# A change to a kernel

A Trainium2 kernel in raw Bass. Each change is traced through the code before it is run; then its result is given, and at the end why.

## The inputs

From the reference program:

~~~python
D_MODEL = 2048
BATCH = 1
SEQ = 256
DEPTH = 1
DEC_BATCH = 1
DEC_SEQ = 64
PAST_LEN = 256
CHUNK = 64
N_HEADS = 8
QK_NOPE = 128
ROPE_DIM = 64
V_DIM = 128
Q_LORA = 512
KV_LORA = 512
ATTN_W = N_HEADS * V_DIM
CONV_CH = D_MODEL - ATTN_W
D_MIX = ATTN_W + CONV_CH
CONV_W = 3
D_IN = Q_LORA + KV_LORA + ROPE_DIM + 3 * CONV_CH
IN_SPLITS = (Q_LORA, Q_LORA + KV_LORA, Q_LORA + KV_LORA + ROPE_DIM,
             Q_LORA + KV_LORA + ROPE_DIM + CONV_CH, Q_LORA + KV_LORA + ROPE_DIM + 2 * CONV_CH)
N_GROUPS = 4
EXPERTS_PER_GROUP = 8
N_EXPERTS = N_GROUPS * EXPERTS_PER_GROUP
TOP_K = 2
D_FF_EXPERT = 512
MOE_BLOCK = 128
QBLK = 128
ROPE_THETA = 10000.0
EPS = 1e-6
ATTN_SCALE = (QK_NOPE + ROPE_DIM) ** -0.5
kernel_name = 'hymba_mla_shortconv_hiermoe_stream_step'
~~~

The reference program's inputs, by name, type and shape:

~~~text
x_prompt: float32 [1, 256, 2048]
x_sample: float32 [1, 64, 2048]
cache_kv_latent: float32 [1, 1, 256, 512]
cache_k_rope: float32 [1, 1, 256, 64]
state_conv: float32 [1, 1, 2, 1024]
norm_mix: float32 [1, 2048]
w_in: float32 [1, 2048, 4160]
norm_q: float32 [1, 512]
w_uq: float32 [1, 512, 1536]
norm_kv: float32 [1, 512]
w_uk: float32 [1, 512, 8, 128]
w_uv: float32 [1, 512, 8, 128]
conv_w: float32 [1, 3, 1024]
norm_attn_out: float32 [1, 1024]
norm_conv_out: float32 [1, 1024]
w_o: float32 [1, 2048, 2048]
norm_ffn: float32 [1, 2048]
w_router_group: float32 [1, 2048, 4]
b_router_group: float32 [1, 4]
w_router_expert: float32 [1, 2048, 4, 8]
b_router_expert: float32 [1, 4, 8]
w_gate: float32 [1, 32, 2048, 512]
w_up: float32 [1, 32, 2048, 512]
w_down: float32 [1, 32, 512, 2048]
norm_final: float32 [2048]
~~~

## The kernel

This version passes the check below. Parts that the changes do not touch are left out, as marked.

~~~python
from contextlib import ExitStack
import concourse.bass as bass
from concourse import mybir
F32 = mybir.dt.float32
F32R = mybir.dt.float32r
I32 = mybir.dt.int32
U32 = mybir.dt.uint32
ALU = mybir.AluOpType
ACT = mybir.ActivationFunctionType
AX = mybir.AxisListType.X
P = 128
D = 2048
SEQ, DEC, PAST = 256, 64, 256
T = SEQ + DEC
TILES = ((0, 128), (128, 128), (256, 64))
# ... lines 16 to 22 left out
KC = D // P
LC = QL // P
KEYS = T + PAST
G, EPG = 4, 8
NE = G * EPG
FF = 512
B = 32
MAXB = -(-T // B)
EPS = 1e-6
SCALE = float(QKD) ** -0.5
SLOTS = 6
SLOT = 4096
RB = 6
SSQ_BANK, ACC_BANK = 6, 7
NEG = -3.0e38
C_ID, C_ROT, C_TRI, C_DUP, C_DROT = 0, 128, 256, 384, 512
C_FOLD, C_THR, C_IOTA, C_COS = 640, 704, 704 + MAXB, 704 + MAXB + P
C_SIN = C_COS + T
C_ALL = C_SIN + T
P_MIX, P_Q, P_KV, P_CONV, P_AO, P_CO, P_ST = 0, 16, 20, 24, 48, 56, 64
P_ALL = 80
# ... lines 44 to 46 left out
def slot_of_item(n):
    return n % SPLIT_SLOTS if n < W_PAIR else n % SLOTS
def projections():
    p = [(f"cq{m}", W_CQ + m // 2, P * (m % 2), P) for m in range(LC)]
    p += [(f"ckv{m}", W_KV + m // 2, P * (m % 2), P) for m in range(LC)]
    p += [("kr", W_KR, 0, ROPE)]
    for j in range(NCH // 2):
        p += [(f"{name}{2 * j + i}", W_CONV + 3 * j + k, P * i, P) for k, name in enumerate("ChB") for i in range(2)]
    return p
# ... lines 56 to 62 stand in the diff
        jobs += [(f"C{2 * j + k}", "act") for k in range(2)]
        jobs += [(f"h{2 * j + k}", "dve") for k in range(2)]
        jobs += [(f"B{2 * j + k}", "dve") for k in range(2)]
        if j == 0:
            jobs += [("okv0", "act"), ("okv1", "act"), ("okv2", "act"), ("okr", "act")]
    jobs += [(f"V{t}_{v}", "act") for t in range(5) for v in range(2)]
    jobs += [("ulast", "act")]
# ... lines 70 to 86 left out
def trunk_layer_kernel(nc: bass.Bass, a):
    jobs = psum_jobs()
    job_index = {name: i for i, (name, _) in enumerate(jobs)}
    drain_count = {}
    for name, engine in jobs:
        drain_count[name] = 1 + sum(1 for n, e in jobs[:job_index[name]] if e == engine)
    splits = projections()
    split_index = {name: u for u, (name, _, _, _) in enumerate(splits)}
    with ExitStack() as ctx:
        def sb(name, shape, dt=F32):
            return ctx.enter_context(nc.sbuf_tensor(name, shape, dt))
        def sem(name):
            return ctx.enter_context(nc.semaphore(name))
# ... lines 100 to 109 left out
        xT_lo = nc.alloc_sbuf_tensor_at("xT_lo", [P, KC, T], F32R, offset=hreg_at)
        xT_hi = nc.alloc_sbuf_tensor_at("xT_hi", [P, KC, T], F32R, offset=hreg_at + 4 * 3 * D)
# ... lines 112 to 115 left out
        const = sb("const", [P, C_ALL])
        par = sb("par", [P, P_ALL])
        ones = sb("ones", [P, P])
        work = sb("work", [P, 5160])
        small = sb("small", [P, 64])
        tables = sb("tables", [1, 3, NE], I32)
        ps = ctx.enter_context(nc.psum_tensor("ps", [P, 8, 512], F32))
# ... lines 123 to 127 left out
        xT_raw = work[:, 3456:4480].rearrange("p (b c t) -> p b c t", b=2, c=4)
# ... lines 129 to 142 left out
        eps_col = small[:, 62:63]
# ... lines 144 to 148 left out
        par_rows = work[0:P_ALL, 1280:1280 + P]
# ... lines 150 to 162 left out
        brow = cq[:, :, :].rearrange("p c t -> p (c t)")[:, 576:612]
# ... lines 164 to 168 left out
        hsum, hsd, hrs = (work[:, w0 + 12 + 3 * k:w0 + 15 + 3 * k] for k in range(3))
        w0 += 24
        lg = work[:, w0:w0 + 24].rearrange("p (i g) -> p i g", i=3)
        le = work[:, w0 + 24:w0 + 120].rearrange("p (i e) -> p i e", i=3)
        m8 = work[:, w0 + 120:w0 + 144].rearrange("p (i e) -> p i e", i=3)
        v8 = work[:, w0 + 144:w0 + 168].rearrange("p (i e) -> p i e", i=3)
        el = work[:, w0 + 168:w0 + 192].rearrange("p (i e) -> p i e", i=3)
# ... lines 176 to 179 left out
        eid = work[:, w0 + 246:w0 + 252].rearrange("p (i k) -> p i k", i=3)
        gate = work[:, w0 + 252:w0 + 258].rearrange("p (i k) -> p i k", i=3)
        dest, rank, high, place, placex = (
            work[:, w0 + 258 + 6 * k:w0 + 264 + 6 * k].rearrange("p (i k) -> p i k", i=3) for k in range(5))
        w0 += 288
        hot = work[:, w0:w0 + 192].rearrange("p (i k e) -> p i k e", i=3, k=2)
        hot2 = work[:, w0 + 192:w0 + 288].rearrange("p (i e) -> p i e", i=3)
        slot_of = work[:, w0 + 288:w0 + 384].rearrange("p (i e) -> p i e", i=3)
        prod_flat = work[:, w0 + 384:w0 + 576]
        prod = work[:, w0 + 384:w0 + 576].rearrange("p (i k e) -> p i k e", i=3, k=2)
        cmp = work[:, w0 + 576:w0 + 576 + NE * (MAXB - 1)].rearrange("p (e j) -> p e j", e=NE)
        w0 += 576 + NE * (MAXB - 1)
        extra, xincl, xexcl = (work[:, w0 + NE * k:w0 + NE * k + NE] for k in range(3))
        w0 += 3 * NE
        i8 = sb("i8", [P, 2, 3, 8], U32)
# ... lines 195 to 202 left out
        xx = mflat[:, 4160:4672].rearrange("p (c j s) -> p c j s", c=4, j=4)
        gTx = mflat[0:B, 4672:4992]
        cqflat = cq[:, :, :].rearrange("p c t -> p (c t)")
        yx = [work[0:B, 0:512], work[0:B, 512:1024], cqflat[0:B, 0:512], cqflat[0:B, 512:1024]]
        eq = work[:, 2560:3328].rearrange("p (i k s) -> p i k s", i=3, k=2)
        pick = work[:, 3328:3712].rearrange("p (i s) -> p i s", i=3)
        pickr = work[:, 3712:4096].rearrange("p (i s) -> p i s", i=3)
        gpick = work[:, 4096:4480].rearrange("p (i s) -> p i s", i=3)
        eqx = work[:, 4480:4672].rearrange("p (i k s) -> p i k s", i=3, k=2)
# ... lines 212 to 218 stand in the diff
        drained = {"act": sem("drained_act"), "dve": sem("drained_dve")}
        s_ones = sem("s_ones")
        xT_hi_ready, xT_lo_ready = sem("xT_hi_ready"), sem("xT_lo_ready")
        w_hi_ready, w_lo_ready = sem("w_hi_ready"), sem("w_lo_ready")
        x_squared, x_rooted, x_scaled = sem("x_squared"), sem("x_rooted"), sem("x_scaled")
        ssq_full, rooted, normed = sem("ssq_full"), sem("rooted"), sem("normed")
        kr_ready, conv_squared, heads_summed = sem("kr_ready"), sem("conv_squared"), sem("heads_summed")
        sq_summed, pool_step = sem("sq_summed"), sem("pool_step")
        ulast_ready = sem("ulast_ready")
        q_ready, max_ready, p_ready = sem("q_ready"), sem("max_ready"), sem("p_ready")
        wo_half_used = sem("wo_half_used")
        s_xagain, s_router, s_gffn, s_gfin = sem("s_xagain"), sem("s_router"), sem("s_gffn"), sem("s_gfin")
        hg_ready, h_squared, logits_full = sem("hg_ready"), sem("h_squared"), sem("logits_full")
        hot_ready, route_in, route_act, route_pe = sem("hot_ready"), sem("route_in"), sem("route_act"), sem("route_pe")
# ... lines 233 to 245 stand in the diff
        s_out, s_stage, s_final = sem("s_out"), sem("s_stage"), sem("s_final")
        xp, xs = a["x_prompt"][0], a["x_sample"][0]
        x_src = (xp[0:128, :], xp[128:256, :], xs)
# ... lines 249 to 253 left out
        def bank(name):
            return ps[:, job_index[name] % RB, :]
        def full(name):
            return job_index[name] + 1
        def claim(pe, name):
            n = job_index[name] - RB
            if n >= 0:
                before, engine = jobs[n]
                pe.wait_ge(drained[engine], drain_count[before])
# ... lines 263 to 269 left out
        def w_raw(u, half):
            _, n, col, width = splits[u]
# ... lines 272 to 311 left out
        def late_loads(sp):
            sp.wait_ge(psum_full, full(f"K{H - 1}_1"))
            for i in range(4):
                v = a["w_router_group"][0].rearrange("(i p c) e -> i p c e", p=P, c=4)
                sp.dma_start(wr[:, 4 * i:4 * i + 4, 0:G], v[i]).then_inc(s_router, 16)
                v = a["w_router_expert"][0].rearrange("(i p c) g e -> i p c (g e)", p=P, c=4)
                sp.dma_start(wr[:, 4 * i:4 * i + 4, G:G + NE], v[i]).then_inc(s_router, 16)
            sp.dma_start(brow[:, 0:G], a["b_router_group"].to_broadcast([P, G])).then_inc(s_router, 16)
            sp.dma_start(brow[:, G:G + NE],
                         a["b_router_expert"].rearrange("a g e -> a (g e)").to_broadcast([P, NE])).then_inc(s_router, 16)
            sp.dma_start(gain, a["norm_ffn"].to_broadcast([P, D])).then_inc(s_gffn, 16)
            sp.wait_ge(psum_full, full(f"PV{H - 1}"))
            sp.wait_ge(s_stage, 64)
            sp.wait_ge(ssq_full, 4)
            for i, (t0, tn) in enumerate(TILES):
                sp.dma_start(xtile[0:tn, i, :], x_src[i]).then_inc(s_xagain, 16)
# ... lines 328 to 333 left out
        def wait_slot_free(sp, last):
            if last in split_index:
                sp.wait_ge(w_lo_ready, 2 * split_index[last] + 2)
            elif last.startswith("half"):
                sp.wait_ge(wo_half_used, int(last[4:]) + 1)
            else:
                sp.wait_ge(psum_full, full(last))
        block = ctx.enter_context(nc.Block())
# ... lines 342 to 350 stand in the diff
                elif n >= SPLIT_SLOTS:
                    sp.wait_ge(psum_full, full(splits[-1][0]))
                for dst, src in parts:
                    sp.dma_start(dst, src).then_inc(slot_full[slot_of_item(n)], 16)
                if n == W_O + 5:
                    late_loads(sp)
            for i in range(SLOTS):
                wait_slot_free(sp, used_by[holder[i]])
                for dst, src in expert_slot(i, a["w_gate"][0, 0], a["w_up"][0, 0], a["w_down"][0, 0]):
                    sp.dma_start(dst, src).then_inc(slot_full[i], 16)
# ... lines 361 to 369 stand in the diff
            for i, (t0, tn) in enumerate(TILES):
                sp.wait_ge(fin_ready, i + 1)
                out = a["y_prompt"][0][t0:t0 + tn, :] if i < 2 else a["y_sample"][0]
                sp.dma_start(out, xtile[0:tn, i, :]).then_inc(s_final, 16)
            sp.wait_ge(s_final, 48)
            sp.wait_ge(s_out, 64)
# ... lines 376 to 381 stand in the diff
                               a["cache_k_rope"][0, 0].rearrange("(i p) r -> p i r", p=P)).then_inc(s_cache, 16)
            steps = [0]
            for which, (squares, last) in enumerate(((sq_q, "cq3"), (sq_kv, "ckv3"))):
                pool.wait_ge(drained["act"], drain_count[last])
                for m in range(1, LC):
                    ins = pool.tensor_tensor(squares[:, 0, :], squares[:, 0, :], squares[:, m, :], ALU.add)
# ... lines 388 to 397 left out
            def running_sum(acc, count, ready, summed):
                for c in range(count):
                    ready(c)
                    src = sq[:, c % 2, :]
                    if c:
                        pool.wait_ge(summed, c)
                        ins = pool.tensor_tensor(acc, acc, src, ALU.add)
# ... lines 405 to 409 left out
            for s, name in enumerate(("conv_prompt", "conv_sample")):
# ... lines 411 to 416 left out
            pool.dma_start(gain, a["norm_final"].rearrange("(a d) -> a d", a=1).to_broadcast([P, D])).then_inc(s_gfin, 16)
        @block.tensor
        def _(pe):
# ... lines 420 to 430 stand in the diff
                        last = pe.transpose(b[:, c * tn:(c + 1) * tn], xnorm[i][0:tn, f:f + P], ident[0:tn, 0:tn])
                    last.then_inc(psum_full, 1)
            def project(name):
                b = claim(pe, name)
                u = split_index[name]
                width = splits[u][3]
# ... lines 437 to 442 stand in the diff
                    pe.matmul(out, hi, xT_lo[:, c, :], start=False, stop=False)
                    last = pe.matmul(out, lo, xT_hi[:, c, :], start=False, stop=c == KC - 1)
                last.then_inc(psum_full, 1)
# ... lines 446 to 452 stand in the diff
                project(f"ckv{m}")
                if m == 1:
                    pe.wait_ge(s_ones, 2)
                    sum_squares(sq_summed, 1, sq_q[:, 0, :], SSQ_BANK)
            project("kr")
            pe.wait_ge(s_cache, 48)
# ... lines 459 to 468 left out
            for name, col in (("krdup", C_DUP), ("krrot", C_DROT)):
                pe.matmul(claim(pe, name)[:, 0:T], const[0:ROPE, col:col + P], kraw, start=True, stop=True).then_inc(psum_full, 1)
# ... lines 471 to 575 left out
            def output(n):
                b = [claim(pe, f"wo{n}_{i}") for i in range(3)]
                for half in range(2):
# ... lines 579 to 582 left out
                    for j in range(8):
# ... lines 584 to 589 left out
                        first, final = half == 0 and j == 0, half == 1 and j == 7
# ... lines 591 to 609 left out
            def router_logits(n, i):
                tn = TILES[i][1]
                pe.wait_ge(drained["act"], drain_count[f"rt{n}_{i}"])
# ... lines 613 to 632 left out
            tri = const[:, C_TRI:C_TRI + P]
            b = ps[:, SSQ_BANK, :]
            pe.matmul(b[:, 0:32], tri, hot2[:, 0, :], start=True, stop=True)
            pe.matmul(b[:, 32:64], ones[:, :], hot2[:, 0, :], start=True, stop=False)
# ... lines 637 to 645 stand in the diff
                    for j in range(4):
                        last = pe.matmul(ps[B * j:B * (j + 1), 0, :], pk[0:tn, i, cols],
                                         xn[0:tn, i, 4 * j:4 * j + 4, :].rearrange("t c q -> t (c q)"), start=i == 0, stop=i == 2)
                last.then_inc(signal, 1)
            def gathered_T(signal):
                for c in range(4):
                    last = pe.transpose(ps[:, 1, P * c:P * (c + 1)], gsb[:, P * c:P * (c + 1)], ident)
                last.then_inc(signal, 1)
            def gates_T(src, width, signal):
                for i, (t0, tn) in enumerate(TILES):
                    last = pe.transpose(ps[0:width, 0, t0:t0 + tn], src[0:tn, i, :], ident[0:tn, 0:tn])
                last.then_inc(signal, 1)
            def gate_up(x, s):
                w = ring[:, s, :].rearrange("p (m c n) -> p m c n", m=2, c=4)
                for c in (0, 2):
                    for m in range(2):
                        for o in range(2):
                            r = B * (2 * m + o)
                            last = pe.matmul(ps[r:r + B, 2, :], x[:, c + o, s, :], w[:, m, c + o, :],
                                             start=s == 0 and c == 0, stop=s == 3 and c == 2)
                return last
            def fold(signal):
                for c in range(4):
                    last = pe.matmul(ps[:, 3, 64 * c:64 * c + 64], hsb[:, c, :], const[:, C_FOLD:C_FOLD + 64], start=True, stop=True)
                last.then_inc(signal, 1)
            def down(s):
                w = ring[:, s, :].rearrange("p (c n) -> p c n", c=2)
                for c in range(2):
                    for j in range(4):
                        last = pe.matmul(ps[B * j:B * (j + 1), 4, :], hT[:, 2 * (s - 4) + c, :], w[:, c, 512 * j:512 * j + 512],
                                         start=s == 4 and c == 0, stop=s == 5 and c == 1)
                return last
            def combine(gates, rows, full_sem, free_sem, value):
                for u in range(12):
                    i, n = u // 4, u % 4
                    t0, tn = TILES[i]
                    if u >= 3:
                        pe.wait_ge(free_sem, value(u - 2))
                    pe.matmul(ps[0:tn, 5 + u % 3, :], gates[:, t0:t0 + tn], rows[n], start=True, stop=True).then_inc(full_sem, 1)
            def extra_blocks(q, comb_before, e):
                count = pe.value_load(tables[0:1, 1, bass.ds(e, 1)], min_val=1, max_val=MAXB)
                with pe.If(count > 1):
                    before = pe.value_load(tables[0:1, 0, bass.ds(e, 1)], min_val=0, max_val=64)
                    with pe.Fori(1, count) as k:
                        x = before + k
                        pe.wait_ge(x_pick, x)
                        pe.wait_ge(gt_copied, q + 1)
                        gather(pickrx, slice(0, B), x_gathered)
# ... lines 694 to 717 stand in the diff
            gathered_T(transposed)
            pe.wait_ge(routed, 3)
            with pe.Fori(0, NE // 4) as q:
                comb_before = q * 12 + 1
                for b in range(4):
                    e = q * 4 + b
                    pe.wait_ge(xg_ready, e + 1)
                    for s in range(4):
                        pe.wait_ge(slot_full[s], e * 32 + expert_count(s))
                        gate_up(xg, s).then_inc(weights_used, 1)
                    if b == 3:
                        pe.wait_ge(pick_ready, q + 2)
                    cols = slice(B * ((b + 1) % 4), B * ((b + 1) % 4) + B)
                    if b == 1:
                        pe.wait_ge(gt_copied, q + 1)
                    gather(pickr, cols, gathered)
                    pe.wait_ge(h_copied, e + 1)
                    fold(folded)
# ... lines 736 to 741 stand in the diff
                        pe.wait_ge(slot_full[s], e * 32 + expert_count(s))
                        if s == 4 and b:
                            pe.wait_ge(y_copied, e)
                        down(s).then_inc(weights_used, 1)
# ... lines 746 to 748 left out
                drained_extra = pe.value_load(tables[0:1, 2, bass.ds(q * 4 + 3, 1)], min_val=12, max_val=12 * 64)
                pe.wait_ge(x_added, drained_extra)
                combine(gT, [yg[:, 512 * n:512 * n + 512] for n in range(4)], comb_full, comb_added, lambda v: q * 12 + (v + 1))
        @block.scalar
        def _(act):
# ... lines 754 to 767 stand in the diff
                act.wait_ge(x_squared, i + 1)
                act.activation(xsd[0:tn, i:i + 1], xss[0:tn, i:i + 1], ACT.Sqrt, bias=eps_col[0:tn, :], scale=1.0 / D).then_inc(x_rooted, 1)
            act.wait_ge(psum_full, full("par"))
            drain("par", act.copy(par[:, :], bank("par")[:, 0:P_ALL]))
            def split_hi(u):
                if u >= len(splits):
                    return
                _, n, _, width = splits[u]
                act.wait_ge(slot_full[slot_of_item(n)], slot_count(n))
                if u >= 2:
# ... lines 778 to 789 stand in the diff
                for m in range(LC):
                    split_hi(split_index[f"{name}{m}"] + 2)
                    if name == "ckv" and m == 3:
                        act.wait_ge(ssq_full, 1)
                        root_of("q", ps[:, SSQ_BANK, 0:T], QL)
                    act.wait_ge(psum_full, full(f"{name}{m}"))
                    act.copy(dst[:, m, 0:T], bank(f"{name}{m}")[:, 0:T])
                    drain("", act.activation(sqd[:, m, :], bank(f"{name}{m}")[:, 0:T], ACT.Square))
# ... lines 798 to 801 left out
            drain("kr", act.copy(kraw, bank("kr")[0:ROPE, 0:T]))
            for i in range(2):
                act.wait_ge(psum_full, full(f"cc{i}"))
                drain("cc", act.copy(ckv[:, :, T + P * i:T + P * (i + 1)], bank(f"cc{i}").rearrange("p (c k) -> p c k", c=LC)))
            act.wait_ge(psum_full, full("ckr"))
            drain("ckr", act.copy(krt[:, T:T + 256], bank("ckr")[:, 0:256]))
            def conv_square(c):
                act.wait_ge(drained["dve"], drain_count[f"B{c}"])
# ... lines 810 to 812 left out
            for j in range(NCH // 2):
                for i in range(2):
# ... lines 815 to 818 left out
                    drain("C", act.copy(csb[:, i, :], bank(f"C{2 * j + i}")[:, 0:T]))
# ... lines 820 to 910 left out
            act.activation(hsd, hsum, ACT.Sqrt, bias=eps_col[:, :], scale=1.0 / D).then_inc(route_act, 1)
# ... lines 912 to 915 left out
            def copy_gathered(src_full, value, signal):
                act.wait_ge(src_full, value)
                act.copy(gsb, ps[:, 0, :]).then_inc(signal, 1)
            def copy_xT(dst, src_full, value, signal):
                act.wait_ge(src_full, value)
                act.copy(dst.rearrange("p c j s -> p (c j s)"), ps[:, 1, :]).then_inc(signal, 1)
            def copy_gate_up(signal):
                act.copy(hsb.rearrange("p c q -> p q c"), ps[:, 2, :].rearrange("p (q c) -> p q c", c=4)).then_inc(signal, 1)
            def silu(signal):
                act.activation(sil, ps[:, 3, 0:256].rearrange("p (c m s) -> p c m s", c=4, m=2)[:, :, 0, :], ACT.Silu).then_inc(signal, 1)
            def copy_result(rows, signal):
                for j in range(4):
                    last = act.copy(rows[j], ps[B * j:B * (j + 1), 4, :])
                last.then_inc(signal, 1)
            def extra_blocks(e):
                count = act.value_load(tables[0:1, 1, bass.ds(e, 1)], min_val=1, max_val=MAXB)
                with act.If(count > 1):
                    before = act.value_load(tables[0:1, 0, bass.ds(e, 1)], min_val=0, max_val=64)
                    with act.Fori(1, count) as k:
                        x = before + k
                        copy_gathered(x_gathered, x, x_copied)
                        copy_xT(xx, x_transposed, x, x_ready)
# ... lines 938 to 948 stand in the diff
            act.wait_ge(routed, 3)
            with act.Fori(0, NE // 4) as q:
                for b in range(4):
# ... lines 952 to 958 left out
                    if b == 0:
                        act.wait_ge(gt_full, q + 1)
                        act.wait_ge(comb_added, q * 12 + 1)
                        act.copy(gT, ps[:, 0, 0:T]).then_inc(gt_copied, 1)
# ... lines 963 to 967 left out
            for i, (t0, tn) in enumerate(TILES):
                act.wait_ge(comb_added, 12 * (NE // 4 - 1) + 4 * (i + 1) + 1)
                act.activation(r2[0:tn, D * i:D * (i + 1)], xtile[0:tn, i, :], ACT.Square, accum_out=xss[0:tn, i:i + 1]).then_inc(fin_squared, 1)
                act.wait_ge(fin_squared, i + 1)
                act.activation(xsd[0:tn, i:i + 1], xss[0:tn, i:i + 1], ACT.Sqrt, bias=eps_col[0:tn, :], scale=1.0 / D).then_inc(fin_rooted, 1)
        @block.vector
        def _(dve):
            step = [0]
            def link(ins):
                step[0] += 1
                ins.then_inc(dve_step, 1)
                dve.wait_ge(dve_step, step[0])
            def drain(name, ins):
                ins.then_inc(drained["dve"], 1)
            dve.memset(ones[:, :], 1.0).then_inc(s_ones, 1)
            dve.memset(eps_col, EPS).then_inc(s_ones, 1)
            def scale_x(i):
                tn = TILES[i][1]
# ... lines 986 to 1008 stand in the diff
                width = splits[u][3]
                for half in range(2):
                    dve.wait_ge(w_hi_ready, 2 * u + half + 1)
                    f = slice(8 * half, 8 * half + 8)
                    dve.tensor_tensor(w_lo[:, u % 2, f, 0:width], w_raw(u, half), w_hi[:, u % 2, f, 0:width].bitcast(F32),
                                      ALU.subtract).then_inc(w_lo_ready, 1)
            scale_x(0)
# ... lines 1016 to 1025 stand in the diff
                dve.wait_ge(rooted, which)
                link(dve.reciprocal(rs, rs))
                for m, dst in enumerate(chunks):
                    dve.scalar_tensor_tensor(dst, dst, par[:, gains + m:gains + m + 1], rs, ALU.mult, ALU.mult).then_inc(normed, 1)
            def rotate(out, plain, swapped, a_, b_, name):
                if name == "krrot":
                    dve.wait_ge(psum_full, full("krdup"))
                    drain("krdup", dve.tensor_tensor(a_, plain, cos, ALU.mult))
# ... lines 1034 to 1036 left out
                drain(name, dve.tensor_tensor(b_, swapped, sin, ALU.mult))
# ... lines 1038 to 1042 left out
            rotate(krt[:, 0:T], bank("krdup")[:, 0:T], bank("krrot")[:, 0:T], rot_a, rot_b, "krrot").then_inc(kr_ready, 1)
# ... lines 1044 to 1064 left out
                drain("B", dve.tensor_tensor(mix[:, 8 + c, SEQ:T], b[:, SEQ:T], cv[:, SEQ + 2:UE - 2], ALU.mult))
# ... lines 1066 to 1132 left out
            for n in range(4):
                f = slice(512 * n, 512 * n + 512)
                for i, (t0, tn) in enumerate(TILES):
# ... lines 1136 to 1138 left out
                    if i < 2:
                        drain(name, dve.tensor_tensor(h, b, h, ALU.add))
                    else:
                        link(dve.tensor_tensor(h, b[0:64, :], h, ALU.add))
                        drain(name, dve.tensor_tensor(h, b[64:128, :], h, ALU.add))
                    dve.wait_ge(drained["dve"], drain_count[name])
                    dve.tensor_tensor(xn[0:tn, i, 4 * n:4 * n + 4, :].rearrange("t c q -> t q c"),
                                      h.rearrange("t (q c) -> t q c", c=4), gain[0:tn, f].rearrange("t (q c) -> t q c", c=4),
                                      ALU.mult).then_inc(hg_ready, 1)
            dve.wait_ge(h_squared, 12)
            dve.tensor_reduce(hsum, hss, AX, ALU.add).then_inc(route_in, 1)
            dve.wait_ge(route_act, 1)
            link(dve.reciprocal(hrs, hsd))
            link(dve.memset(lg, NEG))
            dve.wait_ge(logits_full, 12)
# ... lines 1154 to 1164 stand in the diff
            link(dve.tensor_tensor(ghot, iota[:, 0:G].unsqueeze(1).to_broadcast([P, 3, G]),
                                   gidx.unsqueeze(2).to_broadcast([P, 3, G]), ALU.is_equal))
            gsel = prod_flat[:, 0:96].rearrange("p (i g e) -> p i g e", i=3, g=G)
            link(dve.tensor_tensor(gsel, le.rearrange("p i (g e) -> p i g e", g=G),
# ... lines 1169 to 1176 stand in the diff
            link(dve.tensor_tensor(hot, iota.unsqueeze(1).unsqueeze(1).to_broadcast([P, 3, 2, NE]),
                                   eid.unsqueeze(3).to_broadcast([P, 3, 2, NE]), ALU.is_equal))
            dve.tensor_tensor(hot2, hot[:, :, 0, :], hot[:, :, 1, :], ALU.add).then_inc(hot_ready, 1)
            dve.wait_ge(route_act, 2)
            link(dve.tensor_reduce(gsum, gx, AX, ALU.add))
            link(dve.reciprocal(gp, gsum))
            dve.wait_ge(route_act, 3)
            link(dve.tensor_scalar(den, ev, 1.0, None, ALU.add))
            link(dve.reciprocal(rden, den))
            link(dve.tensor_tensor(gate[:, :, 0], gp, rden, ALU.mult))
# ... lines 1187 to 1216 stand in the diff
                    tn = TILES[i][1]
                    dve.wait_ge(full_sem, value(u + 1))
                    h = xtile[0:tn, i, 512 * n:512 * n + 512]
                    dve.tensor_tensor(h, ps[0:tn, 5 + u % 3, :], h, ALU.add).then_inc(signal, 1)
# ... lines 1221 to 1227 stand in the diff
                    before = dve.value_load(tables[0:1, 0, bass.ds(e, 1)], min_val=0, max_val=64)
                    with dve.Fori(1, count) as k:
                        x = before + k
                        done = [0]
                        def link_x(ins):
                            done[0] += 1
# ... lines 1234 to 1249 stand in the diff
                def link_q(ins):
                    done[0] += 1
                    ins.then_inc(blk_step, 1)
                    dve.wait_ge(blk_step, q * links + done[0])
                for b in range(4):
                    e = q * 4 + b
                    link_q(dve.tensor_copy(dest, placex))
                    link_q(dve.tensor_scalar(placex, placex, -512.0, None, ALU.add))
                    if b == 3:
# ... lines 1259 to 1265 stand in the diff
                assert done[0] == links, done
                add_results(comb_full, lambda v: q * 12 + v, comb_added)
            dve.wait_ge(s_gfin, 16)
            for i, (t0, tn) in enumerate(TILES):
                dve.wait_ge(fin_rooted, i + 1)
                link(dve.reciprocal(xrs[0:tn, i:i + 1], xsd[0:tn, i:i + 1]))
                dve.scalar_tensor_tensor(xtile[0:tn, i, :], xtile[0:tn, i, :], xrs[0:tn, i:i + 1], gain[0:tn, :],
                                         ALU.mult, ALU.mult).then_inc(fin_ready, 1)
# ... lines 1274 to 1319 left out
~~~

## The check

Each version is built for the chip and then run in the instruction-level simulator with its race detector on. The run must end, and the outputs must be finite and agree with the reference within bounds. A version can fail by a data race, a semaphore race, a deadlock, NaN or inf, wrong values, a read of memory that it has not written, or a refusal by the build. The simulator fills memory that was never written with NaN and refuses most reads of bytes that still belong to an earlier tile.

## Change 1, to the kernel above

~~~diff
--- before.py
+++ after.py
@@ -56,7 +56,7 @@
 KT = ((0, 128), (128, 128), (256, 128), (384, 128), (512, 64))
 def psum_jobs():
     jobs = [("par", "act")]
-    jobs += [(f"xt{i}_{k}", "dve") for i in range(3) for k in range(4)]
+    jobs += [(f"xt{i}_{k}", "dve") for k in range(4) for i in range(3)]
     jobs += [(f"cq{m}", "act") for m in range(LC)] + [(f"ckv{m}", "act") for m in range(LC)]
     jobs += [("kr", "act"), ("cc0", "act"), ("cc1", "act"), ("ckr", "act"), ("krdup", "dve"), ("krrot", "dve")]
     for j in range(NCH // 2):
@@ -212,7 +212,7 @@
         pickx = work[:, 4672:4768].rearrange("p (i s) -> p i s", i=3)
         pickrx = work[:, 4768:4864].rearrange("p (i s) -> p i s", i=3)
         gpickx = work[:, 4864:4960].rearrange("p (i s) -> p i s", i=3)
-        s_const, s_par, s_cache = sem("s_const"), sem("s_par"), sem("s_cache")
+        s_const, s_par, s_par_pool, s_cache = sem("s_const"), sem("s_par"), sem("s_par_pool"), sem("s_cache")
         s_x = [sem(f"s_x{i}") for i in range(3)]
         slot_full = [sem(f"slot_full{i}") for i in range(SLOTS)]
         psum_full = sem("psum_full")
@@ -233,13 +233,14 @@
         routed = sem("routed")
         dve_step = sem("dve_step")
         conv_summed = sem("conv_summed")
+        gates_ready, x_gates = sem("gates_ready"), sem("x_gates")
         pick_ready, gathered, g_copied, transposed = sem("pick_ready"), sem("gathered"), sem("g_copied"), sem("transposed")
         xg_ready, weights_used, h_copied, folded = sem("xg_ready"), sem("weights_used"), sem("h_copied"), sem("folded")
         silu_ready, hT_ready, y_copied = sem("silu_ready"), sem("hT_ready"), sem("y_copied")
         gt_full, gt_copied, comb_full, comb_added = sem("gt_full"), sem("gt_copied"), sem("comb_full"), sem("comb_added")
         x_pick, x_gathered, x_copied, x_transposed = sem("x_pick"), sem("x_gathered"), sem("x_copied"), sem("x_transposed")
-        x_ready, x_gu, x_hcopied, x_folded = sem("x_ready"), sem("x_gu"), sem("x_hcopied"), sem("x_folded")
-        x_silu, x_hT, x_ycopied, extra_done = sem("x_silu"), sem("x_hT"), sem("x_ycopied"), sem("extra_done")
+        x_ready, x_hcopied, x_folded = sem("x_ready"), sem("x_hcopied"), sem("x_folded")
+        x_silu, x_hT, x_ycopied, extra_used = sem("x_silu"), sem("x_hT"), sem("x_ycopied"), sem("extra_used")
         x_gtfull, x_gtcopied, x_full, x_added = sem("x_gtfull"), sem("x_gtcopied"), sem("x_full"), sem("x_added")
         blk_step, x_step = sem("blk_step"), sem("x_step")
         fin_squared, fin_rooted, fin_ready = sem("fin_squared"), sem("fin_rooted"), sem("fin_ready")
@@ -342,9 +343,9 @@
         @block.sync
         def _(sp):
             sp.dma_start(xtile[:, 0, :], x_src[0]).then_inc(s_x[0], 16)
-            sp.dma_start(const[:, :], a["const"]).then_inc(s_const, 16)
             sp.dma_start(xtile[:, 1, :], x_src[1]).then_inc(s_x[1], 16)
             sp.dma_start(xtile[0:64, 2, :], x_src[2]).then_inc(s_x[2], 16)
+            sp.dma_start(const[:, :], a["const"]).then_inc(s_const, 16)
             for n, parts, _ in w1:
                 if item_before[n] is not None:
                     wait_slot_free(sp, used_by[item_before[n]])
@@ -361,9 +362,9 @@
             sp.wait_ge(routed, 3)
             with sp.Fori(1, NE) as e:
                 before = sp.value_load(tables[0:1, 0, bass.ds(e, 1)], min_val=0, max_val=64)
-                sp.wait_ge(extra_done, before + 1)
                 for i in range(SLOTS):
                     sp.wait_ge(weights_used, e * SLOTS + (i + 1 - SLOTS))
+                    sp.wait_ge(extra_used, before * SLOTS + (i + 1))
                     w = [a[k][0, bass.ds(e, 1)].rearrange("a b c -> (a b) c") for k in ("w_gate", "w_up", "w_down")]
                     for dst, src in expert_slot(i, *w):
                         sp.dma_start(dst, src).then_inc(slot_full[i], 16)
@@ -376,6 +377,11 @@
             sp.wait_ge(s_stage, 64)
         @block.gpsimd
         def _(pool):
+            pool.dma_start(par_rows[P_CO:P_CO + 8, :], a["norm_conv_out"].rearrange("a (c p) -> (a c) p", p=P)).then_inc(s_par_pool, 16)
+            pool.dma_start(par_rows[P_CONV:P_CONV + 24, :],
+                           a["conv_w"][0].rearrange("j (c p) -> (j c) p", p=P)).then_inc(s_par_pool, 16)
+            pool.dma_start(par_rows[P_ST:P_ST + 16, :],
+                           a["state_conv"][0, 0].rearrange("j (c p) -> (j c) p", p=P)).then_inc(s_par_pool, 16)
             pool.dma_start(cstage, a["cache_kv_latent"][0, 0].rearrange("(i p) l -> p i l", p=P)).then_inc(s_cache, 16)
             for k in range(2):
                 pool.dma_start(ckrstage[:, :, ROPE * k:ROPE * (k + 1)],
@@ -420,11 +426,13 @@
             def wait_weights(n):
                 pe.wait_ge(slot_full[slot_of_item(n)], slot_count(n))
             pe.wait_ge(s_const, 16)
-            pe.wait_ge(s_par, 16 * 7)
+            pe.wait_ge(s_par, 16 * 4)
+            pe.wait_ge(s_par_pool, 16 * 3)
             pe.transpose(claim(pe, "par")[:, 0:P_ALL], par_rows, ident[0:P_ALL, 0:P_ALL]).then_inc(psum_full, 1)
-            for i, (t0, tn) in enumerate(TILES):
-                pe.wait_ge(x_scaled, i + 1)
-                for k in range(4):
+            for k in range(4):
+                for i, (t0, tn) in enumerate(TILES):
+                    if k == 0:
+                        pe.wait_ge(x_scaled, i + 1)
                     b = claim(pe, f"xt{i}_{k}")
                     for c in range(4):
                         f = P * (4 * k + c)
@@ -437,6 +445,8 @@
                 for c in range(KC):
                     if c % 8 == 0:
                         pe.wait_ge(w_lo_ready, 2 * u + 1 + c // 8)
+                    if u == 0 and c % 4 == 0:
+                        pe.wait_ge(xT_lo_ready, 3 * (c // 4) + 3)
                     hi, lo = w_hi[:, u % 2, c, 0:width], w_lo[:, u % 2, c, 0:width]
                     out = b[0:width, 0:T]
                     pe.matmul(out, hi, xT_hi[:, c, :], start=c == 0, stop=False)
@@ -446,7 +456,6 @@
             def sum_squares(summed, count, src, bank):
                 pe.wait_ge(summed, count)
                 pe.matmul(ps[:, bank, 0:T], ones[:, :], src, start=True, stop=True).then_inc(ssq_full, 1)
-            pe.wait_ge(xT_lo_ready, 12)
             for m in range(LC):
                 project(f"cq{m}")
             for m in range(LC):
@@ -637,9 +646,9 @@
             pe.matmul(b[:, 32:64], tri, hot2[:, 1, :], start=False, stop=True)
             pe.matmul(b[0:64, 64:96], ones[:, 0:64], hot2[:, 0, :], start=True, stop=False)
             pe.matmul(b[0:64, 64:96], ones[:, 0:64], hot2[:, 1, :], start=False, stop=False)
-            pe.matmul(b[0:64, 64:96], tri[0:64, 0:64], hot2[0:64, 2, :], start=False, stop=True)
+            pe.matmul(b[0:64, 64:96], tri[0:64, 0:64], hot2[0:64, 2, :], start=False, stop=True).then_inc(route_pe, 1)
             for i, (t0, tn) in enumerate(TILES):
-                last = pe.matmul(b[:, 96:128], ones[0:tn, :], hot2[0:tn, i, :], start=i == 0, stop=i == 2)
+                last = pe.matmul(ps[:, ACC_BANK, 0:NE], ones[0:tn, :], hot2[0:tn, i, :], start=i == 0, stop=i == 2)
             last.then_inc(route_pe, 1)
             def gather(pk, cols, signal):
                 for i, (t0, tn) in enumerate(TILES):
@@ -694,24 +703,23 @@
                         pe.wait_ge(x_copied, x)
                         pe.wait_ge(xg_ready, e + 2)
                         gathered_T(x_transposed)
+                        pe.wait_ge(x_gates, x)
                         gates_T(gpickx, B, x_gtfull)
                         pe.wait_ge(x_ready, x)
                         for s in range(4):
-                            last = gate_up(xx, s)
-                        last.then_inc(x_gu, 1)
+                            gate_up(xx, s).then_inc(extra_used, 1)
                         pe.wait_ge(x_hcopied, x)
                         fold(x_folded)
                         pe.wait_ge(x_hT, x)
                         pe.wait_ge(y_copied, e + 1)
                         for s in (4, 5):
-                            last = down(s)
-                        last.then_inc(extra_done, 1)
+                            down(s).then_inc(extra_used, 1)
                         pe.wait_ge(x_ycopied, x)
                         pe.wait_ge(x_gtcopied, x)
                         pe.wait_ge(comb_added, comb_before)
                         pe.wait_ge(x_added, x * 12)
                         combine(gTx, yx, x_full, x_added, lambda v: x * 12 + v)
-            pe.sem_inc(extra_done, 1)
+            pe.sem_inc(extra_used, SLOTS)
             pe.wait_ge(pick_ready, 1)
             gather(pickr, slice(0, B), gathered)
             pe.wait_ge(g_copied, 1)
@@ -736,6 +744,7 @@
                     pe.wait_ge(g_copied, e + 2)
                     gathered_T(transposed)
                     if b == 0:
+                        pe.wait_ge(gates_ready, q + 1)
                         gates_T(gpick, P, gt_full)
                     pe.wait_ge(hT_ready, e + 1)
                     for s in (4, 5):
@@ -754,14 +763,11 @@
             def drain(name, ins):
                 ins.then_inc(drained["act"], 1)
             loads = ((P_MIX, a["norm_mix"], 16), (P_Q, a["norm_q"], 4), (P_KV, a["norm_kv"], 4),
-                     (P_AO, a["norm_attn_out"], 8), (P_CO, a["norm_conv_out"], 8))
+                     (P_AO, a["norm_attn_out"], 8))
             for first, src, n in loads:
                 act.dma_start(par_rows[first:first + n, :], src.rearrange("a (c p) -> (a c) p", p=P)).then_inc(s_par, 16)
-            act.dma_start(par_rows[P_CONV:P_CONV + 24, :],
-                           a["conv_w"][0].rearrange("j (c p) -> (j c) p", p=P)).then_inc(s_par, 16)
-            act.dma_start(par_rows[P_ST:P_ST + 16, :],
-                           a["state_conv"][0, 0].rearrange("j (c p) -> (j c) p", p=P)).then_inc(s_par, 16)
             act.wait_ge(s_ones, 2)
+            act.activation(small[:, 63:64], eps_col, ACT.Sqrt)
             for i, (t0, tn) in enumerate(TILES):
                 act.wait_ge(s_x[i], 16)
                 act.activation(xnorm[i][0:tn, :], xtile[0:tn, i, :], ACT.Square, accum_out=xss[0:tn, i:i + 1]).then_inc(x_squared, 1)
@@ -778,12 +784,12 @@
                     act.wait_ge(psum_full, full(splits[u - 2][0]))
                 for half in range(2):
                     act.copy(w_hi[:, u % 2, 8 * half:8 * half + 8, 0:width], w_raw(u, half)).then_inc(w_hi_ready, 1)
-            for i, (t0, tn) in enumerate(TILES):
-                for k in range(4):
+            for k in range(4):
+                for i, (t0, tn) in enumerate(TILES):
                     act.wait_ge(drained["dve"], drain_count[f"xt{i}_{k}"])
-                    act.copy(xT_hi[:, 4 * k:4 * k + 4, t0:t0 + tn], xT_raw[:, k % 2, :, 0:tn]).then_inc(xT_hi_ready, 1)
-                if i:
-                    split_hi(i - 1)
+                    act.copy(xT_hi[:, 4 * k:4 * k + 4, t0:t0 + tn], xT_raw[:, (3 * k + i) % 2, :, 0:tn]).then_inc(xT_hi_ready, 1)
+                if k in (1, 3):
+                    split_hi(k // 2)
             def root_of(which, src, width):
                 act.activation(rs, src, ACT.Sqrt, bias=eps_col[:, :], scale=1.0 / width).then_inc(rooted, 1)
             def latent(name, dst, sqd):
@@ -938,11 +944,11 @@
                         act.wait_ge(x_gtfull, x)
                         act.wait_ge(x_added, x * 12)
                         act.copy(gTx, ps[0:B, 0, 0:T]).then_inc(x_gtcopied, 1)
-                        act.wait_ge(x_gu, x)
+                        act.wait_ge(extra_used, x * SLOTS + 4)
                         copy_gate_up(x_hcopied)
                         act.wait_ge(x_folded, x)
                         silu(x_silu)
-                        act.wait_ge(extra_done, x + 1)
+                        act.wait_ge(extra_used, x * SLOTS + 6)
                         copy_result(yx, x_ycopied)
             copy_gathered(gathered, 1, g_copied)
             copy_xT(xg, transposed, 1, xg_ready)
@@ -986,23 +992,24 @@
                 dve.wait_ge(x_rooted, i + 1)
                 link(dve.reciprocal(xrs[0:tn, i:i + 1], xsd[0:tn, i:i + 1]))
                 dve.tensor_scalar(xnorm[i][0:tn, :], xtile[0:tn, i, :], xrs[0:tn, i:i + 1], None, ALU.mult).then_inc(x_scaled, 1)
-            def xT_low(i, k):
+            def xT_low(v):
+                k, i = v // 3, v % 3
                 t0, tn = TILES[i]
-                dve.wait_ge(xT_hi_ready, 4 * i + k + 1)
-                dve.tensor_tensor(xT_lo[:, 4 * k:4 * k + 4, t0:t0 + tn], xT_raw[:, k % 2, :, 0:tn],
+                dve.wait_ge(xT_hi_ready, v + 1)
+                dve.tensor_tensor(xT_lo[:, 4 * k:4 * k + 4, t0:t0 + tn], xT_raw[:, v % 2, :, 0:tn],
                                   xT_hi[:, 4 * k:4 * k + 4, t0:t0 + tn].bitcast(F32), ALU.subtract).then_inc(xT_lo_ready, 1)
-            def xT_tile(i):
-                t0, tn = TILES[i]
-                for k in range(4):
-                    if i or k >= 2:
-                        dve.wait_ge(xT_lo_ready, 4 * i + k - 1)
+            def xT_jobs(first, end):
+                for v in range(first, end):
+                    k, i = v // 3, v % 3
+                    tn = TILES[i][1]
+                    if v >= 2:
+                        dve.wait_ge(xT_lo_ready, v - 1)
                     dve.wait_ge(psum_full, full(f"xt{i}_{k}"))
                     drain("xt", dve.tensor_tensor(
-                        xT_raw[:, k % 2, :, 0:tn], bank(f"xt{i}_{k}")[:, 0:4 * tn].rearrange("p (c t) -> p c t", c=4),
+                        xT_raw[:, v % 2, :, 0:tn], bank(f"xt{i}_{k}")[:, 0:4 * tn].rearrange("p (c t) -> p c t", c=4),
                         par[:, P_MIX + 4 * k:P_MIX + 4 * k + 4].unsqueeze(2).to_broadcast([P, 4, tn]), ALU.mult))
-                    if k:
-                        xT_low(i, k - 1)
-                xT_low(i, 3)
+                    if v:
+                        xT_low(v - 1)
             def split_lo(u):
                 if u >= len(splits):
                     return
@@ -1016,10 +1023,10 @@
             scale_x(1)
             scale_x(2)
             dve.wait_ge(drained["act"], drain_count["par"])
-            xT_tile(0)
-            xT_tile(1)
+            xT_jobs(0, 6)
             split_lo(0)
-            xT_tile(2)
+            xT_jobs(6, 12)
+            xT_low(11)
             for u in range(1, split_index["kr"] + 1):
                 split_lo(u)
             def scale_chunks(which, chunks, gains):
@@ -1154,11 +1161,15 @@
             for i, (t0, tn) in enumerate(TILES):
                 b = ps[0:tn, ACC_BANK, 36 * i:36 * i + 36]
                 for dst, c0, cn in ((lg, 0, G), (le, G, NE)):
-                    link(dve.scalar_tensor_tensor(dst[0:tn, i, 0:cn], b[:, c0:c0 + cn], hrs[0:tn, i:i + 1],
-                                                  brow[0:tn, c0:c0 + cn], ALU.mult, ALU.add))
+                    last = dve.scalar_tensor_tensor(dst[0:tn, i, 0:cn], b[:, c0:c0 + cn], hrs[0:tn, i:i + 1],
+                                                    brow[0:tn, c0:c0 + cn], ALU.mult, ALU.add)
+            link(last)
             for i in range(3):
-                link(dve.max(m8[:, i, :], lg[:, i, :]))
-                link(dve.max_index(i8[:, 0, i, :], m8[:, i, :], lg[:, i, :]))
+                last = dve.max(m8[:, i, :], lg[:, i, :])
+            link(last)
+            for i in range(3):
+                last = dve.max_index(i8[:, 0, i, :], m8[:, i, :], lg[:, i, :])
+            link(last)
             dve.tensor_tensor(gx, lg[:, :, 0:G], m8[:, :, 0:1].to_broadcast([P, 3, G]), ALU.subtract).then_inc(route_in, 1)
             link(dve.tensor_copy(gidx, i8[:, 0, :, 0]))
             iota = const[:, C_IOTA:C_IOTA + NE]
@@ -1169,8 +1180,11 @@
                                    ghot.unsqueeze(3).to_broadcast([P, 3, G, EPG]), ALU.mult))
             link(dve.tensor_reduce(el, gsel.rearrange("p i g e -> p i e g"), AX, ALU.add))
             for i in range(3):
-                link(dve.max(v8[:, i, :], el[:, i, :]))
-                link(dve.max_index(i8[:, 1, i, :], v8[:, i, :], el[:, i, :]))
+                last = dve.max(v8[:, i, :], el[:, i, :])
+            link(last)
+            for i in range(3):
+                last = dve.max_index(i8[:, 1, i, :], v8[:, i, :], el[:, i, :])
+            link(last)
             dve.tensor_tensor(dv, v8[:, :, 1], v8[:, :, 0], ALU.subtract).then_inc(route_in, 1)
             link(dve.tensor_copy(eidx, i8[:, 1, :, 0:2]))
             link(dve.scalar_tensor_tensor(eid, gidx.unsqueeze(2).to_broadcast([P, 3, 2]), float(EPG), eidx, ALU.mult, ALU.add))
@@ -1187,30 +1201,20 @@
             link(dve.tensor_tensor(gate[:, :, 1], gate[:, :, 0], ev, ALU.mult))
             dve.wait_ge(route_pe, 1)
             b = ps[:, SSQ_BANK, :]
-            link(dve.tensor_tensor(cmp, b[:, 96:128].unsqueeze(2).to_broadcast([P, NE, MAXB - 1]),
-                                   const[:, C_THR:C_THR + MAXB - 1].unsqueeze(1).to_broadcast([P, NE, MAXB - 1]), ALU.is_gt))
-            link(dve.tensor_reduce(extra, cmp, AX, ALU.add))
-            link(dve.tensor_tensor_scan(xincl, extra, extra, 0.0, ALU.add, ALU.bypass))
-            link(dve.tensor_tensor(xexcl, xincl, extra, ALU.subtract))
-            dve.tensor_copy(tables[0:1, 0, :], xexcl[0:1, :]).then_inc(routed, 1)
-            dve.tensor_scalar(tables[0:1, 1, :], extra[0:1, :], 1.0, None, ALU.add).then_inc(routed, 1)
-            dve.tensor_scalar(tables[0:1, 2, :], xincl[0:1, :], 12.0, 12.0, ALU.mult, ALU.add).then_inc(routed, 1)
-            link(dve.tensor_copy(slot_of[:, 0:2, :], b[:, 0:64].rearrange("p (i e) -> p i e", i=2)))
+            dve.tensor_copy(slot_of[:, 0:2, :], b[:, 0:64].rearrange("p (i e) -> p i e", i=2))
             link(dve.tensor_copy(slot_of[0:64, 2, :], b[0:64, 64:96]))
-            for k in range(2):
-                link(dve.tensor_tensor(prod[:, :, k, :], hot[:, :, k, :], slot_of, ALU.mult))
+            link(dve.tensor_tensor(prod, hot, slot_of.unsqueeze(2).to_broadcast([P, 3, 2, NE]), ALU.mult))
             link(dve.tensor_reduce(rank, prod, AX, ALU.add))
+            dve.scalar_tensor_tensor(place, eid, float(B), rank, ALU.mult, ALU.add)
             link(dve.tensor_scalar(high, rank, float(B), -1.0e6, ALU.is_ge, ALU.mult))
-            link(dve.scalar_tensor_tensor(place, eid, float(B), rank, ALU.mult, ALU.add))
             link(dve.tensor_tensor(place, place, high, ALU.add))
-            link(dve.scalar_tensor_tensor(placex, eid, 512.0, rank, ALU.mult, ALU.add))
-            def pick_tokens(link, where, width, eq, pick, pickr, gpick, signal):
+            def pick_tokens(link, where, width, eq, pick, pickr, gpick, signal, gates_signal):
                 link(dve.tensor_tensor(eq, const[:, C_IOTA:C_IOTA + width].unsqueeze(1).unsqueeze(1).to_broadcast([P, 3, 2, width]),
                                        where.unsqueeze(3).to_broadcast([P, 3, 2, width]), ALU.is_equal))
                 link(dve.tensor_tensor(pick, eq[:, :, 0, :], eq[:, :, 1, :], ALU.add))
+                dve.tensor_tensor(pickr, pick, hrs.unsqueeze(2).to_broadcast([P, 3, width]), ALU.mult).then_inc(signal, 1)
                 link(dve.tensor_tensor(eq, eq, gate.unsqueeze(3).to_broadcast([P, 3, 2, width]), ALU.mult))
-                link(dve.tensor_tensor(gpick, eq[:, :, 0, :], eq[:, :, 1, :], ALU.add))
-                dve.tensor_tensor(pickr, pick, hrs.unsqueeze(2).to_broadcast([P, 3, width]), ALU.mult).then_inc(signal, 1)
+                dve.tensor_tensor(gpick, eq[:, :, 0, :], eq[:, :, 1, :], ALU.add).then_inc(gates_signal, 1)
             def add_results(full_sem, value, signal):
                 for u in range(12):
                     i, n = u // 4, u % 4
@@ -1221,7 +1225,7 @@
             def times_up(signal):
                 dve.tensor_tensor(hT, sil, ps[:, 3, 0:256].rearrange("p (c m s) -> p c m s", c=4, m=2)[:, :, 1, :],
                                   ALU.mult).then_inc(signal, 1)
-            x_links = 5
+            x_links = 4
             def extra_blocks(e):
                 count = dve.value_load(tables[0:1, 1, bass.ds(e, 1)], min_val=1, max_val=MAXB)
                 with dve.If(count > 1):
@@ -1234,16 +1238,26 @@
                             ins.then_inc(x_step, 1)
                             dve.wait_ge(x_step, x * x_links + done[0])
                         link_x(dve.tensor_scalar(dest, dest, float(-B), None, ALU.add))
-                        pick_tokens(link_x, dest, B, eqx, pickx, pickrx, gpickx, x_pick)
+                        pick_tokens(link_x, dest, B, eqx, pickx, pickrx, gpickx, x_pick, x_gates)
                         assert done[0] == x_links
                         dve.wait_ge(x_silu, x)
                         times_up(x_hT)
                         add_results(x_full, lambda v: before * 12 + (k * 12 + v - 12), x_added)
-            pick_tokens(link, place, P, eq, pick, pickr, gpick, pick_ready)
+            pick_tokens(link, place, P, eq, pick, pickr, gpick, pick_ready, gates_ready)
+            dve.wait_ge(route_pe, 2)
+            link(dve.tensor_tensor(cmp, ps[:, ACC_BANK, 0:NE].unsqueeze(2).to_broadcast([P, NE, MAXB - 1]),
+                                   const[:, C_THR:C_THR + MAXB - 1].unsqueeze(1).to_broadcast([P, NE, MAXB - 1]), ALU.is_gt))
+            link(dve.tensor_reduce(extra, cmp, AX, ALU.add))
+            link(dve.tensor_tensor_scan(xincl, extra, extra, 0.0, ALU.add, ALU.bypass))
+            link(dve.tensor_tensor(xexcl, xincl, extra, ALU.subtract))
+            dve.tensor_copy(tables[0:1, 0, :], xexcl[0:1, :]).then_inc(routed, 1)
+            dve.tensor_scalar(tables[0:1, 1, :], extra[0:1, :], 1.0, None, ALU.add).then_inc(routed, 1)
+            dve.tensor_scalar(tables[0:1, 2, :], xincl[0:1, :], 12.0, 12.0, ALU.mult, ALU.add).then_inc(routed, 1)
+            link(dve.scalar_tensor_tensor(placex, eid, 512.0, rank, ALU.mult, ALU.add))
             dve.sem_inc(comb_added, 1)
             dve.sem_inc(x_added, 12)
             dve.sem_inc(x_step, x_links)
-            links = 13
+            links = 12
             dve.wait_ge(routed, 3)
             with dve.Fori(0, NE // 4) as q:
                 done = [0]
@@ -1259,7 +1273,7 @@
                         dve.wait_ge(gathered, q * 4 + 4)
                         dve.wait_ge(gt_full, q + 1)
                         link_q(dve.tensor_scalar(place, place, float(-P), None, ALU.add))
-                        pick_tokens(link_q, place, P, eq, pick, pickr, gpick, pick_ready)
+                        pick_tokens(link_q, place, P, eq, pick, pickr, gpick, pick_ready, gates_ready)
                     dve.wait_ge(silu_ready, e + 1)
                     times_up(hT_ready)
                     extra_blocks(e)
~~~

### Trace

1. Hunks in order.
- `psum_jobs`: xt jobs become k-outer, job index 1+3k+i, bank (1+v)%6 with v=3k+i.
- New semaphores `s_par_pool`, `gates_ready`, `x_gates`, `extra_used`; `x_gu`, `extra_done` removed.
- SP: `const` load moves after the x loads; the expert loop waits on `extra_used` per slot.
- Pool: three `par_rows` loads move here from ACT.
- PE: two par waits; xt loop k-outer; `xT_lo_ready` wait moved into `project`; `route_pe` incremented twice; expert totals go to `ps[:, ACC_BANK, 0:NE]`; extra blocks increment `extra_used`; waits on `x_gates`, `gates_ready`.
- ACT: four par loads, a new Sqrt into `small[:, 63:64]`, xT_hi copies k-outer, `extra_used` waits.
- DVE: `xT_jobs`, fewer links in routing, `pick_tokens` reordered, table block moved later, `x_links = 4`, `links = 12`.

2. Par loads. ACT issues four DMAs, 64 = `16 * 4`; Pool issues three, 48 = `16 * 3`. Both waits take the full count. Rows: ACT 0:16, 16:20, 20:24, 48:56; Pool 56:64, 24:48, 64:80, so all 80 rows are written once before the transpose. `const` is read by PE after `s_const` 16.

3. New Sqrt. It reads `eps_col` after `act.wait_ge(s_ones, 2)` and writes column 63; `eps_col` is column 62. Its neighbours are the Square into `xnorm` and `xss`. The views of `xss`, `xsd`, `xrs` are left out; no printed line names column 63.

4. xt pipeline. PE: v=0,1,2 wait `x_scaled` 1,2,3; v=5 (job 6) claims after `par` drains; v=11 (job 12) after job 6. DVE drains in order v, so `drain_count` = v+1. Can `xT_raw[:, v % 2]` be overwritten early? Drain v waits `xT_lo_ready` ≥ v-1, that is `xT_low(v-2)` done, and that op waited `xT_hi_ready` ≥ v-1, so ACT's copy of v-2 is also done. `xT_low(v-2)` is issued in trip v-1, before the wait. `xT_low(v-1)` reads raw v-1 after `xT_hi_ready` ≥ v, which follows ACT's wait on drain v-1. ACT uses slot `(3 * k + i) % 2`, the same. Increments: `xT_low` 0..4, 5..10, 11, twelve in all.

5. `project`, u=0. Chunk c=0 needs k=0 for three tiles: wait 3; c=4: 6; c=8: 9; c=12: 12. Each low implies its hi. Later projections follow the wait for 12 on PE.

6. Cycle among splits? `split_hi(0)` follows ACT copy v=5, which needs drain 6, issued inside `xT_jobs(0, 6)` before `split_lo(0)` waits `w_hi_ready` 1 and 2. `split_hi(1)` follows v=11; `split_lo(1)` comes after `xT_low(11)`. `project("cq0")` needs only `w_lo_ready` 2. `claim("cq0")` (job 13) waits on DVE drain 7, reached without `cq0`. No cycle forms.

7. `extra_used`. It starts at 6 from `pe.sem_inc(extra_used, SLOTS)`. The printed `x = before + k` gives 1 for the first extra block, if `before` is an exclusive count from 0. Then gate_up takes the value 7..10 and down 11, 12. ACT waits `x * SLOTS + 4` = 10 and `+ 6` = 12; for x=2, 16 and 18. SP for expert e with `before` = n waits 6n+i+1. For n=0 that is 1..6, met by the initial 6. For n=1 it is 7..12, slot i released by the matmul on slot i of block 1. All increments come from PE, and the Trainium skill, TensorE page, states matmuls end in program order. With several blocks in expert e-1, `before` counts the last, so the slot stays held.

8. Totals in bank 7. The matmul at `ps[:, ACC_BANK, 0:NE]` overwrites router logits in columns 0:32. `hot2` is read by the preceding matmuls; its wait on `hot_ready` lies in left-out lines, and `hot2` derives from `lg`, `le` after `link(last)` on the logit reads. After `route_pe` 1 DVE reads bank 6 while PE writes bank 7: different banks. The count: the `cmp` read waits `route_pe` 2. An earlier `route_pe` increment is not printed; the old wait for 1 after the single increment fits none. Next writer of bank 7 is `combine` at u=2, inside `pe.Fori` after `pe.wait_ge(routed, 3)`; `routed` follows the linked `cmp` chain. Bank 6 is rewritten at u=1, equally late.

9. Dropped links. The six logit ops write disjoint parts of `lg`, `le`, then `link(last)`; the memset of `lg` was linked before. The three `max` write separate `m8[:, i]`, link, then `max_index`. The Trainium skill, PSUM page, gives VectorE a strict FIFO queue, and the VectorE page warns that a read after write on the engine needs a semaphore; each reader here sits behind a wait on a later instruction's completion. The unlinked `slot_of[:, 0:2]` copy is followed by a linked copy before `prod`. The unlinked `place` write is followed by linked `high`, then `place + high`. `prod` takes two SBUF inputs from partition 0, three free dims, like the `hot` op's pattern. Rows 64:128 of `slot_of[:, 2]` were read before the change too and feed no valid token row in `pk[0:tn]`.

10. `pick_tokens`. Links: eq, pick, eq*gate = 3. `x_links`: 1+3 = 4; start 4, first wait `x * 4 + 1` = 5. `links`: 4×2 + 1 + 3 = 12; the old 13 had 4 in `pick_tokens`. `pickr` reads linked `pick`; `eq *= gate` follows the linked `pick` read.

11. Last op now unlinked: `gpick` reads `eq`; the next call writes `eq`. First call: linked `cmp` ops follow. Loop: `link_q` ops precede the next write. Extra blocks: `link_x(dest)` precedes it. `pickr` reads `pick`, and the link on `eq *= gate` covers it.

12. Gate readers. `gates_T(gpick)` at q=0,b=0 waits `gates_ready` 1, q=7 waits 8; the counts come from the first call and q=0..6. DVE rewrites `gpick` after `gt_full` ≥ q+1 and `pickr` after `gathered` ≥ 4q+4. `gates_T(gpickx)` waits `x_gates` ≥ x. Rewriting `gpickx`, `pickrx` for x+1 follows `add_results` of block x, which waits `x_full`, produced after those PE reads.

13. Moved tables. PE's prologue gather needs only `pick_ready` 1 and writes banks 0 and 1 while DVE reads bank 7. `tables` is read on SP, PE, ACT and DVE after `routed` 3. `placex` is linked before `tensor_copy(dest, placex)`. `x_gu` and `extra_done` have no printed user left; their waits were replaced in step 7.

14. No certain fault was found. The riskiest new access is PE's write of totals over the logits in bank 7, closed through `hot2` and, for its reader, by `dve.wait_ge(route_pe, 2)` and `pe.wait_ge(routed, 3)`. Next come the unlinked DVE writes of step 9, closed by the following `link`. The forecast is a pass, with a possible data race report as the residual risk.

Verdict before the run: it passes the check (chance of passing: 72 in 100).

### Result

The version passed the check.

## Why change 1 passed

A near version failed with a data race:

~~~text
PsumBankConflict: PSUM bank conflict (core 0): DVE READ(ps) and the earlier PE WRITE(ps) both use PSUM bank 6, partitions 0-31, and nothing orders them: the earlier instruction is PE instruction #2277 and engine DVE is only synchronized with PE instructions through #2275.
Prior Instruction I-2983 :  PE Matmult out=[dt.float32@ps_set+3168:[[4096, 128], [1, 32]]] in=[dt.float32@work_set+1560:[[5160, 128], [1, 32]], dt.float32@ones_set:[[128, 128], [1, 128]]] start_tensor_calc=False stop_tensor_calc=False tile_size=(128, 128) tile_position=(0, 0) 
[cut]
~~~

From that version to this one:

~~~diff
--- before.py
+++ after.py
@@ -364,6 +364,6 @@
                 before = sp.value_load(tables[0:1, 0, bass.ds(e, 1)], min_val=0, max_val=64)
                 for i in range(SLOTS):
+                    sp.wait_ge(weights_used, e * SLOTS + (i + 1 - SLOTS))
                     sp.wait_ge(extra_used, before * SLOTS + (i + 1))
-                    sp.wait_ge(weights_used, e * SLOTS + (i + 1 - SLOTS))
                     w = [a[k][0, bass.ds(e, 1)].rearrange("a b c -> (a b) c") for k in ("w_gate", "w_up", "w_down")]
                     for dst, src in expert_slot(i, *w):
@@ -649,5 +649,5 @@
             pe.matmul(b[0:64, 64:96], tri[0:64, 0:64], hot2[0:64, 2, :], start=False, stop=True).then_inc(route_pe, 1)
             for i, (t0, tn) in enumerate(TILES):
-                last = pe.matmul(b[:, 96:128], ones[0:tn, :], hot2[0:tn, i, :], start=i == 0, stop=i == 2)
+                last = pe.matmul(ps[:, ACC_BANK, 0:NE], ones[0:tn, :], hot2[0:tn, i, :], start=i == 0, stop=i == 2)
             last.then_inc(route_pe, 1)
             def gather(pk, cols, signal):
@@ -1246,6 +1246,5 @@
             pick_tokens(link, place, P, eq, pick, pickr, gpick, pick_ready, gates_ready)
             dve.wait_ge(route_pe, 2)
-            b = ps[:, SSQ_BANK, :]
-            link(dve.tensor_tensor(cmp, b[:, 96:128].unsqueeze(2).to_broadcast([P, NE, MAXB - 1]),
+            link(dve.tensor_tensor(cmp, ps[:, ACC_BANK, 0:NE].unsqueeze(2).to_broadcast([P, NE, MAXB - 1]),
                                    const[:, C_THR:C_THR + MAXB - 1].unsqueeze(1).to_broadcast([P, NE, MAXB - 1]), ALU.is_gt))
             link(dve.tensor_reduce(extra, cmp, AX, ALU.add))
~~~

The weakest place is the new early increment of `route_pe`, on the matmul into `b[0:64, 64:96]`. After `dve.wait_ge(route_pe, 1)` VectorE copies `b[:, 0:64]` and `b[0:64, 64:96]` out of bank 6 into `slot_of`, while PE still runs three totals matmuls. In the kernel before the change, the single increment sat on the last of them, so that wait covered all PE writes to the bank.

The line that keeps it right is `pe.matmul(ps[:, ACC_BANK, 0:NE], ...)`: the totals go to bank 7. The `cmp` op reads them there after `dve.wait_ge(route_pe, 2)`.

The near version kept `b[:, 96:128]`. The message's output `ps_set+3168` is 6 × 512 + 96, 32 columns wide, and both flags False mark the `i == 1` matmul, PE #2277. DVE was synchronized only through #2275, likely the matmul with the first increment. The printed part of the message does not name the DVE read; between the waits for `route_pe` 1 and 2 the only DVE reads of bank 6 are the two `slot_of` copies.

The deciding rule is in the Trainium skill, "PSUM — Partial Sum Buffer": two engines on one bank and quadrant at once collide, even at disjoint columns. The message applies the same rule. A run on a chip: not run.

The trace in hindsight. Step 8 decided it: "DVE reads bank 6 while PE writes bank 7". Step 14 ranked the overwrite of the logits higher.

Step 6, "needs only `w_lo_ready` 2", is false: `cq0` also waits `xT_lo_ready` 3, 6, 9 and 12; no cycle follows. Step 13, "writes banks 0 and 1", is false: `gather` writes bank 0; bank 1 belongs to `gathered_T`, after `g_copied` 1.

Steps 3 (views in `small`) and 8 (the `hot_ready` wait, no earlier `route_pe` increment) rested on left-out lines; the pass clears them in the simulator. Step 9 took a later VectorE completion to cover earlier instructions; the race detector accepted it, which settles nothing about the chip.

To carry over. When a PE increment moves earlier so that another engine can start reading PSUM, list every matmul issued between that increment and PE's next wait that covers the read, and check that none writes the bank and quadrant being read; disjoint columns do not separate them.
